# A change to a kernel

A Trainium2 kernel in Tile. Each change is traced through the code before it is run; then its result is given, and at the end why.

## The inputs

From the reference program:

~~~python
D_MODEL = 1024
BATCH = 1
SEQ = 2048
DEPTH = 1
PLE_DIM = 256
EXPAND = 2
D_MIX = EXPAND * D_MODEL
GLA_WIDTH = D_MIX // 2
GLA_HEADS = 4
GLA_KEY_WIDTH = GLA_WIDTH // 2
GLA_HEAD_K = GLA_KEY_WIDTH // GLA_HEADS
GLA_HEAD_V = GLA_WIDTH // GLA_HEADS
GLA_GATE_RANK = 16
GLA_GATE_NORMALIZER = 16.0
GLA_CHUNK = 64
SSD_WIDTH = D_MIX - GLA_WIDTH
SSD_HEAD_DIM = 64
SSD_HEADS = SSD_WIDTH // SSD_HEAD_DIM
SSD_GROUPS = 2
SSD_HEADS_PER_GROUP = SSD_HEADS // SSD_GROUPS
SSD_STATE = 128
SSD_CONV = 4
SSD_CHUNK = 64
SSD_CONV_DIM = SSD_WIDTH + 2 * SSD_GROUPS * SSD_STATE
EPS = 1e-6
SPLIT_SIZES = (GLA_KEY_WIDTH, GLA_KEY_WIDTH, GLA_WIDTH, GLA_WIDTH, GLA_GATE_RANK, SSD_WIDTH, SSD_CONV_DIM, SSD_HEADS)
D_IN_PROJ = sum(SPLIT_SIZES)
kernel_name = 'hymba_gla_ssd_hybrid_block'
_first_inputs = setup_inputs
_narrow_inputs = setup_inputs
~~~

The reference program's inputs, by name, type and shape:

~~~text
x: float32 [1, 2048, 1024]
p: float32 [1, 1, 2048, 256]
norm_w: float32 [1, 1024]
w_in: float32 [1, 1024, 5664]
gla_gate_up: float32 [1, 16, 512]
gla_gate_b: float32 [1, 512]
gla_norm_w: float32 [1, 256]
conv_w: float32 [1, 4, 1536]
conv_b: float32 [1, 1536]
dt_bias: float32 [1, 16]
a_log: float32 [1, 16]
d_skip: float32 [1, 16]
ssd_norm_w: float32 [1, 1024]
w_out: float32 [1, 2048, 1024]
w_pe: float32 [1, 256, 1024]
w_pe_gate: float32 [1, 1024, 1024]
pe_norm_w: float32 [1, 1024]
final_norm_w: float32 [1024]
~~~

## The kernel

This version passes the check below. Parts that the changes do not touch are left out, as marked.

~~~python
from contextlib import ExitStack
import concourse.bass as bass
from concourse import mybir
from concourse._compat import with_exitstack
F32 = mybir.dt.float32
F32R = mybir.dt.float32r
BF16 = mybir.dt.bfloat16
I32 = mybir.dt.int32
AF = mybir.ActivationFunctionType
ALU = mybir.AluOpType
PSUM = bass.MemoryType.PSUM
DRAM = bass.MemoryType.DRAM
P = 128
D = 1024
KT = D // P
TB = 512
NT = TB // P
EPS = 1e-6
GH = 4
SCALE_K = P ** -0.5
C_NW, C_PW, C_FW, C_SW, C_GW, C_D, C_CW, C_CB, C_DTB, C_AL = 0, 8, 16, 24, 32, 34, 42, 90, 102, 118
C_N = 134
M_ID, M_TRI, M_ONE, M_N = 0, 128, 256, 384
SB = {"tmp": 6, "wraw": 2, "whi": 4, "wlo": 4, "rb": 1, "urb": 1, "v": 2, "bc": 2, "sg": 1, "qm": 2, "km": 2, "kn": 1, "st": 2,
      "bt": 1, "ctl": 1, "xs": 1, "cb": 1, "bn": 1, "xd": 2, "xe": 1, "ec": 1, "em": 4, "sq": 1, "lrT": 1}
T_B, T_C, T_XS, T_Z, T_Q, T_K = 0, 2, 4, 12, 20, 24
@with_exitstack
def hybrid_kernel(ctx, tc, x_nat, x_t, p_t, w_t, w_n0, w_n, w_o, w_g, w_p, prm, gup, cst, out):
    nc = tc.nc
    mm = nc.tensor.matmul
    act = nc.scalar.activation
    tt = nc.vector.tensor_tensor
    stt = nc.vector.scalar_tensor_tensor
    NB = x_t.shape[0]
    const = ctx.enter_context(tc.tile_pool(name="const", bufs=1))
    state = ctx.enter_context(tc.tile_pool(name="state", bufs=1))
    big = ctx.enter_context(tc.tile_pool(name="big", bufs=1))
    wp = ctx.enter_context(tc.tile_pool(name="wp", bufs=2))
    sb = ctx.enter_context(tc.tile_pool(name="sb", bufs=2))
    sm = ctx.enter_context(tc.tile_pool(name="sm", bufs=2))
    psd = ctx.enter_context(tc.tile_pool(name="psd", bufs=4, space=PSUM))
    pss = ctx.enter_context(tc.tile_pool(name="pss", bufs=4, space=PSUM))
    dr = ctx.enter_context(tc.tile_pool(name="dr", bufs=2, space=DRAM))
    cf = const.tile([P, M_N], F32, name="cf")
    pr = const.tile([P, C_N], F32, name="pr")
    nc.sync.dma_start(out=pr, in_=prm)
    ht0 = big.tile([P, KT, TB], F32, name="ht", tag="ht")
    raw0 = wp.tile([P, 1152], F32, name="wraw", tag="wraw", bufs=SB["wraw"])
# ... lines 49 to 57 left out
    rst = const.tile([P, TB], BF16, name="rst")
    maski = const.tile([P, P], I32, name="maski")
    eps1 = const.tile([P, 1], F32, name="eps1")
    nc.vector.memset(eps1, EPS)
    eps4 = const.tile([P, 1], F32, name="eps4")
    nc.vector.memset(eps4, 4.0 * EPS)
    aneg = const.tile([P, 16], F32, name="aneg")
    act(out=aneg[:, 0:1], in_=eps1, func=AF.Exp)
    hcw = const.tile([P, 60], F32, name="hcw")
    hgw = const.tile([P, 2], F32, name="hgw")
    gst = const.tile([P, 512], F32R, name="gst")
    def late_consts():
        nc.gpsimd.memset(rst, 1.0)
        nc.gpsimd.memset(rst.rearrange("p (a b) -> p a b", b=P)[:, :, 0:1], 0.0)
        nc.vector.tensor_copy(out=maski, in_=tri)
        nc.vector.tensor_scalar_mul(out=hcw, in0=pr[:, C_CW:C_CW + 60], scalar1=0.5)
        nc.vector.tensor_scalar_mul(out=hgw, in0=pr[:, C_GW:C_GW + 2], scalar1=0.5)
        graw = sb.tile([P, 512], F32, name="graw", tag="tmp", bufs=SB["tmp"])
        nc.sync.dma_start(out=graw, in_=gup)
        nc.scalar.copy(out=gst, in_=graw)
        for r in (32, 96):
            tt(out=gst[r:r + 32], in0=graw[r:r + 32], in1=gst[r:r + 32].bitcast(F32), op=ALU.subtract)
    def first_loads():
        for k in range(4, KT):
            nc.sync.dma_start(out=ht0[:, k, :], in_=x_t[0, :, k, :])
    lrn = state.tile([P, NT, 4, 32], F32, name="lrn")
    nc.gpsimd.memset(lrn, 0.0)
    nc.gpsimd.memset(lrn[:, :, 0:2, 16:17], 1.0)
    am = state.tile([P, NT, P], F32, name="am")
    nc.gpsimd.memset(am, 0.0)
    halo = state.tile([P, 12, 3], F32, name="halo")
    gT = []
    for h in range(GH):
        t = state.tile([P, 256], F32, name=f"gT{h}")
        nc.gpsimd.memset(t, 0.0)
        gT.append(t)
    sS = []
    for g in range(2):
        t = state.tile([P, 512], F32, name=f"sS{g}")
        nc.gpsimd.memset(t, 0.0)
        sS.append(t)
    gD = []
    for h in range(GH):
        t = sm.tile([P, NT + 1], F32, name="gD", tag=f"gD{h}", bufs=2)
        nc.gpsimd.memset(t, 0.0)
        gD.append(t)
    LAST_TAGS = {KT - 4: ("qm", "km", "qm", "km"), KT - 3: ("em", "em", "em", "em")}
    plan = []
    for b in range(NB):
        def natural(src):
            plan.extend((src[i], 1152 if src is w_n0 else 1024, None) for i in range(2))
        def tseq(lst, tags=None):
            plan.extend((s, 1024, tags) for s in lst)
        def oseq(q):
            plan.extend((w_o[q, i], 1024, None) for i in range(4))
        natural(w_n0)
        if b == 0:
            natural(w_n[0])
        tseq([w_t[T_B], w_t[T_C]] + [w_t[T_XS + i] for i in range(2)])
        if b:
            natural(w_n[0])
        tseq([w_t[T_XS + i] for i in range(2, 4)])
        tseq([w_t[T_Q], w_t[T_K]])
        natural(w_n[1])
        tseq([w_t[T_Z + i] for i in range(4)])
        natural(w_n[2])
        tseq([w_t[T_Q + 1], w_t[T_K + 1]])
        tseq([w_t[T_B + 1], w_t[T_C + 1]])
        oseq(2)
        tseq([w_t[T_XS + 4 + i] for i in range(2)])
        natural(w_n[3])
        tseq([w_t[T_XS + 4 + i] for i in range(2, 4)])
        natural(w_n[4])
        tseq([w_t[T_Q + 2], w_t[T_K + 2]])
        oseq(0)
        natural(w_n[5])
        natural(w_n[6])
        tseq([w_t[T_Q + 3], w_t[T_K + 3]])
        tseq([w_t[T_Z + 4 + i] for i in range(4)])
        oseq(1)
        oseq(3)
        for i in range(8):
            if i % 4 == 0:
                tseq([w_p[i // 4]])
            tseq([w_g[i]], LAST_TAGS.get(i) if b == NB - 1 else None)
    ready = []
    cursor = [0]
    def prep_w(raw=None):
        if cursor[0] == len(plan):
            return
        src, n, tags = plan[cursor[0]]
        cursor[0] += 1
        if raw is None:
            raw = wp.tile([P, n], F32, name="wraw", tag="wraw", bufs=SB["wraw"])
# ... lines 152 to 154 left out
        for i in range(2):
            pool, th, tl = (sb, tags[2 * i], tags[2 * i + 1]) if tags else (wp, "whi", "wlo")
            hi = pool.tile([P, hn], F32R, name="whi", tag=th, bufs=SB[th])
            lo = pool.tile([P, hn], F32R, name="wlo", tag=tl, bufs=SB[tl])
            s = raw[:, i * hn:(i + 1) * hn]
            nc.scalar.copy(out=hi, in_=s)
            tt(out=lo, in0=s, in1=hi.bitcast(F32), op=ALU.subtract)
            res.append((hi, lo))
        ready.append(res)
    def take_w():
        while len(ready) < 2 and cursor[0] < len(plan):
            prep_w()
        return ready.pop(0)
    side = []
    def step():
        for g in list(side):
            try:
                next(g)
            except StopIteration:
                side.remove(g)
    def drain(g):
        while g in side:
            step()
    def dense_t(rhi, rlo, n=TB, wt=None):
        ps = psd.tile([P, TB], F32, name="psd")[:, 0:n]
        wt = wt or take_w()
        for i in range(2):
            hi, lo = wt[i]
            for kk in range(4):
                k = 4 * i + kk
                sl = slice(kk * P, (kk + 1) * P)
                mm(out=ps, lhsT=hi[:, sl], rhs=rhi(k), start=(k == 0), stop=False)
                mm(out=ps, lhsT=hi[:, sl], rhs=rlo(k), start=False, stop=False)
                mm(out=ps, lhsT=lo[:, sl], rhs=rhi(k), start=False, stop=(k == KT - 1))
        return ps
    def dense_n(n, ug):
        per = 2 if n == 256 else 1
        banks = [psd.tile([P, TB], F32, name="psd") for _ in range(NT // per)]
        outs = [banks[t // per][:, (t % per) * n:(t % per + 1) * n] for t in range(NT)]
        for i in range(2):
            wt = take_w()
            for t in range(NT):
                for kk in range(4):
                    k = 4 * i + kk
                    hi, lo = wt[kk // 2]
                    sl = slice((kk % 2) * n, (kk % 2 + 1) * n)
                    ts = slice(t * P, (t + 1) * P)
                    first = k == 0 and t % per == 0
                    last = k == KT - 1
                    mm(out=outs[t], lhsT=ug(0, k)[:, ts], rhs=hi[:, sl], start=first, stop=False,
                       skip_group_check=True)
                    mm(out=outs[t], lhsT=ug(0, k)[:, ts], rhs=lo[:, sl], start=False, stop=False,
                       skip_group_check=True)
                    mm(out=outs[t], lhsT=ug(1, k)[:, ts], rhs=hi[:, sl], start=False, stop=last,
                       skip_group_check=True)
            if i == 0:
                step()
        return banks, outs
    def rsqrt_tiny(s, n, scale, eps):
        ms = sm.tile([P, n], F32, name="ms", tag="ms")
        nc.vector.tensor_scalar(out=ms, in0=s, scalar1=scale, scalar2=eps, op0=ALU.mult, op1=ALU.add)
        y = sm.tile([P, n], F32, name="yy", tag="yy")
        sh = sm.tile([P, n], I32, name="sh", tag="sh")
# ... lines 218 to 221 left out
        q = sm.tile([P, n], F32, name="qq", tag="qq")
        c = 0.375 ** 0.5
        tt(out=q, in0=y, in1=y, op=ALU.mult)
        stt(out=q, in0=q, scalar=c, in1=ms, op0=ALU.mult, op1=ALU.mult)
        stt(out=q, in0=q, scalar=-1.25 / c, in1=q, op0=ALU.add, op1=ALU.mult)
        stt(out=y, in0=q, scalar=1.875, in1=y, op0=ALU.add, op1=ALU.mult)
        tt(out=q, in0=y, in1=y, op=ALU.mult)
        stt(out=q, in0=q, scalar=-0.5, in1=ms, op0=ALU.mult, op1=ALU.mult)
        stt(out=y, in0=q, scalar=1.5, in1=y, op0=ALU.add, op1=ALU.mult)
        return y
    def rstd_ln(ps, scale, eps_ap, n=TB, tag="rb"):
        ms = sb.tile([P, n], F32, name="rms", tag="tmp", bufs=SB["tmp"])
        act(out=ms, in_=ps, func=AF.Identity, scale=scale, bias=eps_ap)
        y = sb.tile([P, n], F32, name="rbc", tag=tag, bufs=SB[tag])
        act(out=y, in_=ms, func=AF.Ln)
        act(out=y, in_=y, func=AF.Exp, scale=-0.5)
        q = sb.tile([P, n], F32, name="rq", tag="tmp", bufs=SB["tmp"])
        act(out=q, in_=y, func=AF.Square)
        stt(out=q, in0=q, scalar=-0.5, in1=ms, op0=ALU.mult, op1=ALU.mult)
        stt(out=y, in0=q, scalar=1.5, in1=y, op0=ALU.add, op1=ALU.mult)
        return y
    def sum_bc(*parts, n=TB):
        ps = pss.tile([P, TB], F32, name="pss")[:, 0:n]
        for i, a in enumerate(parts):
            mm(out=ps, lhsT=ones, rhs=a, start=(i == 0), stop=(i == len(parts) - 1))
        return ps
    def rstd_tok(parts, scale, eps, n=TB):
        nt = n // P
        ps = pss.tile([P, TB], F32, name="pss")
        for i, a in enumerate(parts):
            for t in range(nt):
                mm(out=ps[:, t:t + 1], lhsT=a[:, t * P:(t + 1) * P], rhs=ones[:, 0:1],
                   start=(i == 0 and t == 0), stop=(i == len(parts) - 1), skip_group_check=True)
        return rsqrt_tiny(ps[:, 0:nt], nt, scale, eps)
    def bcast_tok(rs, nt=NT):
        dg = sb.tile([P, nt, P], F32, name="dg", tag="tmp", bufs=SB["tmp"])
        for t in range(nt):
            nc.vector.tensor_scalar_mul(out=dg[:, t, :], in0=ident, scalar1=rs[:, t:t + 1])
        return sum_bc(dg.rearrange("p a b -> p (a b)"), n=nt * P)
    class SumSq:
        def __init__(self, eng=None, tag="sq"):
            self.acc = None
            self.tag = tag
            self.eng = eng or nc.gpsimd
        def add(self, src, cs=slice(0, TB), last=False):
            if self.acc is None:
                self.acc = sb.tile([P, TB], F32, name="sq0", tag=self.tag, bufs=SB[self.tag])
                act(out=self.acc, in_=src, func=AF.Square)
                return
            sq = sb.tile([P, cs.stop - cs.start], F32, name="sqt", tag="tmp", bufs=SB["tmp"])
            act(out=sq, in_=src, func=AF.Square)
            if last:
                return (self.acc[:, cs], sq)
            self.eng.tensor_tensor(out=self.acc[:, cs], in0=self.acc[:, cs], in1=sq, op=ALU.add)
    def u_scale_steps(b, res):
        ss = sm.tile([P, NT], F32, name="uss", tag="uss")
        for t in range(NT):
            xn = wp.tile([P, D], F32, name="xn", tag="wraw", bufs=SB["wraw"])
# ... lines 280 to 285 left out
        ps = bcast_tok(rs)
        rb = sb.tile([P, TB], F32, name="urb", tag="urb", bufs=SB["urb"])
        nc.scalar.copy(out=rb, in_=ps)
        res.append(rb)
    def u_steps(b, rb, res, src=None):
        u = big.tile([P, 2, KT, TB], F32R, name="u", tag="u")
        res.append(u)
        for k in range(KT):
            xp = sb.tile([P, TB], F32, name="xp", tag="tmp", bufs=SB["tmp"])
            if src is None:
                nc.sync.dma_start(out=xp, in_=x_t[b, :, k, :])
            stt(out=xp, in0=xp if src is None else src[:, k, :], scalar=pr[:, C_NW + k:C_NW + k + 1], in1=rb, op0=ALU.mult, op1=ALU.mult)
            nc.scalar.copy(out=u[:, 0, k, :], in_=xp)
            eng = nc.gpsimd if src is None or k % 2 else nc.vector
            eng.tensor_tensor(out=u[:, 1, k, :], in0=xp, in1=u[:, 0, k, :].bitcast(F32), op=ALU.subtract)
            yield
    corr = []
    def halo_corr():
        w = hcw[:, 0:48].rearrange("p (c j) -> p c j", j=4)
        c = sm.tile([P, 12, 3], F32, name="corr", tag="corr", bufs=1)
        q = sm.tile([P, 12, 2], F32, name="corq", tag="corq", bufs=1)
        mul = nc.gpsimd.tensor_tensor
        mul(out=c, in0=halo, in1=w[:, :, 0:1].broadcast_to([P, 12, 3]), op=ALU.mult)
        for j in (1, 2):
            n = 3 - j
            mul(out=q[:, :, 0:n], in0=halo[:, :, j:3], in1=w[:, :, j:j + 1].broadcast_to([P, 12, n]), op=ALU.mult)
            mul(out=c[:, :, 0:n], in0=c[:, :, 0:n], in1=q[:, :, 0:n], op=ALU.add)
        corr[:] = [c]
    def conv_silu(ps, cc, dst):
        acc = sb.tile([P, TB], F32, name="acc", tag="tmp", bufs=SB["tmp"])
        w = lambda j: hcw[:, cc * 4 + j:cc * 4 + j + 1]
        act(out=acc, in_=ps, func=AF.Identity, scale=w(3), bias=hcw[:, 48 + cc:49 + cc])
        for j in (2, 1, 0):
            s = 3 - j
            stt(out=acc[:, s:TB], in0=ps[:, 0:TB - s], scalar=w(j), in1=acc[:, s:TB],
                op0=ALU.mult, op1=ALU.add)
        if corr:
            tt(out=acc[:, 0:3], in0=acc[:, 0:3], in1=corr[0][:, cc, :], op=ALU.add)
        nc.vector.tensor_copy(out=halo[:, cc, :], in_=ps[:, TB - 3:TB])
        th = sb.tile([P, TB], F32, name="th", tag="tmp", bufs=SB["tmp"])
        act(out=th, in_=acc, func=AF.Tanh)
        stt(out=dst, in0=th, scalar=1.0, in1=acc, op0=ALU.add, op1=ALU.mult)
    def lr_steps(lrT, dtr, cx):
        lps = pss.tile([P, TB], F32, name="pss")
        for t in range(NT):
            nc.tensor.transpose(out=lps[:, t * P:(t + 1) * P], in_=lrn[:, t].rearrange("p a b -> p (a b)"),
                                identity=ident)
        nc.scalar.copy(out=lrT, in_=lps)
        tt(out=lrT[64:128], in0=lps[64:128], in1=lrT[64:128].bitcast(F32), op=ALU.subtract)
        NS = NT * 16
        flat = lambda a: a.rearrange("p a b -> p (a b)")
        dtf = flat(dtr)
        wk = sb.tile([P, 5, NS], F32, name="wk", tag="tmp", bufs=SB["tmp"])
        e, r, s1, s2, po = (wk[:, i, :] for i in range(5))
        act(out=e, in_=dtf, func=AF.Abs)
        act(out=e, in_=e, func=AF.Exp, scale=-1.0)
        nc.vector.tensor_scalar_add(out=r, in0=e, scalar1=2.0)
        nc.vector.reciprocal(out=r, in_=r)
        tt(out=s1, in0=e, in1=r, op=ALU.mult)
        tt(out=s2, in0=s1, in1=s1, op=ALU.mult)
        nc.vector.tensor_scalar_mul(out=po, in0=s2, scalar1=2.0 / 17)
        for c in (15, 13, 11, 9, 7, 5, 3):
            stt(out=po, in0=po, scalar=2.0 / c, in1=s2, op0=ALU.add, op1=ALU.mult)
        stt(out=po, in0=po, scalar=2.0, in1=s1, op0=ALU.add, op1=ALU.mult)
        dt = sm.tile([P, NT, 16], F32, name="dt", tag="dt", bufs=1)
        stt(out=flat(dt), in0=dtf, scalar=0.0, in1=po, op0=ALU.max, op1=ALU.add)
        dta = sm.tile([P, NT, 16], F32, name="dta", tag="dta", bufs=1)
        tt(out=dta, in0=dt, in1=aneg.unsqueeze(1).broadcast_to([P, NT, 16]), op=ALU.mult)
        yield
        yield
        yield
        yield
        yield
        cps = pss.tile([P, TB], F32, name="pss")
        mm(out=cps[:, 0:NS], lhsT=tri, rhs=flat(dta), start=True, stop=True)
        mm(out=cps[:, NS:2 * NS], lhsT=ones, rhs=flat(dta), start=True, stop=True)
        tps = pss.tile([P, TB], F32, name="pss")
        for t in range(NT):
            mm(out=tps[0:16, t * P:(t + 1) * P], lhsT=dta[:, t, :], rhs=tri, start=True, stop=True)
        ct = sb.tile([P, TB], F32, name="ct", tag="tmp", bufs=SB["tmp"])
        nc.vector.tensor_copy(out=ct[0:16], in_=tps[0:16])
        ect = sb.tile([P, TB], F32, name="ect", tag="tmp", bufs=SB["tmp"])
        act(out=ect[0:16], in_=tps[0:16], func=AF.Exp)
        cd = dr.tile([NT, 16, P], F32, name="cd")
        nc.gpsimd.dma_start(out=cd.rearrange("t h i -> h t i"), in_=ct[0:16].rearrange("h (t i) -> h t i", i=P))
        ecd = dr.tile([NT, 16, P], F32, name="ecd")
        nc.gpsimd.dma_start(out=ecd.rearrange("t h i -> h t i"), in_=ect[0:16].rearrange("h (t i) -> h t i", i=P))
        cum = sm.tile([P, NT, 16], F32, name="cum", tag="cum", bufs=1)
        nc.vector.tensor_copy(out=flat(cum), in_=cps[:, 0:NS])
        elast = sm.tile([P, NT, 16], F32, name="elast", tag="elast", bufs=1)
        act(out=flat(elast), in_=cps[:, NS:2 * NS], func=AF.Exp)
        dte = sm.tile([P, NT, 16], F32, name="dte", tag="dte", bufs=1)
        tt(out=flat(dte), in0=cps[:, NS:2 * NS], in1=flat(cum), op=ALU.subtract)
        act(out=flat(dte), in_=flat(dte), func=AF.Exp)
        cx.update(dt=dt, cum=cum, elast=elast, dte=dte, cd=cd, ecd=ecd)
    def loga_steps(lrT, heads, bcs):
        for h in heads:
            gps = pss.tile([P, TB], F32, name="pss")
            mm(out=gps, lhsT=gst[:, h * P:(h + 1) * P], rhs=lrT, start=True, stop=True)
            e = sb.tile([P, TB], F32, name="ge", tag="tmp", bufs=SB["tmp"])
            act(out=e, in_=gps, func=AF.Abs)
            act(out=e, in_=e, func=AF.Exp, scale=-1.0)
            act(out=e, in_=e, func=AF.Ln, bias=1.0)
            stt(out=e, in0=gps, scalar=0.0, in1=e, op0=ALU.min, op1=ALU.subtract)
            bc = sb.tile([P, NT, P], F32, name="bc", tag="bc", bufs=SB["bc"])
            nc.vector.tensor_tensor_scan(out=bc.rearrange("p a b -> p (a b)"), data0=rst, data1=e,
                                         initial=0.0, op0=ALU.mult, op1=ALU.add)
            bcs[h] = bc
        yield
    def gla_decay(h, bc):
        b63 = sm.tile([P, NT], F32, name="b63", tag="b63")
        nc.vector.tensor_copy(out=b63, in_=bc[:, :, 63])
        gd = sm.tile([P, NT + 1], F32, name="gD", tag=f"gD{h}", bufs=2)
        nc.vector.tensor_copy(out=gd[:, 0:1], in_=gD[h][:, NT:NT + 1])
        tt(out=gd[:, 1:NT + 1], in0=bc[:, :, P - 1], in1=b63, op=ALU.subtract)
        gD[h] = gd
        fs = sm.tile([P, NT], F32, name="fs", tag="fs")
        tt(out=fs, in0=gd[:, 0:NT], in1=b63, op=ALU.add)
        act(out=fs, in_=fs, func=AF.Exp, scale=1.0 / 16)
        tt(out=bc, in0=bc, in1=b63.unsqueeze(2).broadcast_to([P, NT, P]), op=ALU.subtract)
        qm = sb.tile([P, NT, P], F32, name="qm", tag="qm", bufs=SB["qm"])
        km = sb.tile([P, NT, P], F32, name="km", tag="km", bufs=SB["km"])
        act(out=qm, in_=bc, func=AF.Exp, scale=1.0 / 16)
        act(out=km, in_=bc, func=AF.Exp, scale=-1.0 / 16)
        return fs, qm, km
    def gla_steps(h, v, sg, fs, qm, km, mq):
        sps = pss.tile([P, TB], F32, name="pss")
        tps = pss.tile([P, TB], F32, name="pss")
        for t in range(NT):
            mm(out=sps[:, t * P:(t + 1) * P], lhsT=km[:, t, :], rhs=qm[:, t, :], start=True, stop=True)
        nc.vector.copy_predicated(out=am, mask=maski.unsqueeze(1).broadcast_to([P, NT, P]),
                                  data=sps.rearrange("p (a b) -> p a b", b=P))
        for t in range(NT):
            nc.tensor.transpose(out=tps[:, t * P:(t + 1) * P], in_=km[:, t, :], identity=ident)
        kn = sb.tile([P, NT, P], F32, name="kn", tag="kn", bufs=SB["kn"])
        nc.scalar.copy(out=kn.rearrange("p a b -> p (a b)"), in_=tps)
        yield
        ss = sm.tile([P, NT], F32, name="gss", tag="gss")
        rs_in = []
        for i in range(2):
            ops = pss.tile([P, TB], F32, name="pss")
            ups = pss.tile([P, TB], F32, name="pss")
            rs_in.append(ops)
            for j in range(2):
                t = 2 * i + j
                cs = slice(j * 256, (j + 1) * 256)
                mm(out=ups[:, cs], lhsT=kn[:, t, :], rhs=v[:, t, :], start=True, stop=True)
                st = sb.tile([P, 256], F32, name="st", tag="st", bufs=SB["st"])
                act(out=st, in_=gT[h], func=AF.Copy, scale=fs[:, t:t + 1])
                tt(out=gT[h], in0=st, in1=ups[:, cs], op=ALU.add)
                mm(out=ops[:, cs], lhsT=am[:, t, :], rhs=v[:, t, :], start=True, stop=False)
                mm(out=ops[:, cs], lhsT=qm[:, t, :], rhs=st, start=False, stop=True)
                act(out=st, in_=ops[:, cs], func=AF.Square, accum_out=ss[:, t:t + 1])
            if i == 0:
                yield
        rs = rsqrt_tiny(ss, NT, 1.0 / 256, EPS)
        for t in range(NT):
            stt(out=sg[:, t, :], in0=rs_in[t // 2][:, (t % 2) * 256:(t % 2 + 1) * 256],
                scalar=rs[:, t:t + 1], in1=sg[:, t, :], op0=ALU.mult, op1=ALU.mult)
        yield
        for e2 in range(2):
            ps = pss.tile([P, TB], F32, name="pss")
            for t in range(NT):
                nc.tensor.transpose(out=ps[:, t * P:(t + 1) * P], in_=sg[:, t, e2 * P:(e2 + 1) * P],
                                    identity=ident)
            kt = 2 * (h % 2) + e2
            w = hgw[:, e2:e2 + 1]
            act(out=mq[:, 0, kt, :], in_=ps, func=AF.Copy, scale=w)
            stt(out=mq[:, 1, kt, :], in0=ps, scalar=w, in1=mq[:, 0, kt, :].bitcast(F32),
                op0=ALU.mult, op1=ALU.subtract)
            if e2 == 0:
                yield
    def ssd_steps(g, bt, ctl, xs, cx):
        h8 = slice(8 * g, 8 * g + 8)
        S = sS[g]
        S3 = S.rearrange("p (h c) -> p h c", c=64)
        dt, cum, elast, dte, cd, ecd = (cx[n] for n in ("dt", "cum", "elast", "dte", "cd", "ecd"))
        bps = pss.tile([P, TB], F32, name="pss")
        for t in range(NT):
            nc.tensor.transpose(out=bps[:, t * P:(t + 1) * P], in_=bt[:, t, :], identity=ident)
        bn = sb.tile([P, NT, P], F32, name="bn", tag="bn", bufs=SB["bn"])
        nc.scalar.copy(out=bn.rearrange("p a b -> p (a b)"), in_=bps)
        cps = pss.tile([P, TB], F32, name="pss")
        for t in range(NT):
            mm(out=cps[:, t * P:(t + 1) * P], lhsT=bt[:, t, :], rhs=ctl[:, t, :], start=True, stop=True)
        cb = sb.tile([P, NT, P], F32, name="cb", tag="cb", bufs=SB["cb"])
        tt(out=cb, in0=cps.rearrange("p (a b) -> p a b", b=P),
           in1=tri.unsqueeze(1).broadcast_to([P, NT, P]), op=ALU.mult)
        def make_x(t):
            xps = pss.tile([P, TB], F32, name="pss")
            for m in range(4):
                nc.tensor.transpose(out=xps[:, m * P:(m + 1) * P], in_=xs[:, m, t * P:(t + 1) * P], identity=ident)
            xd = sb.tile([P, 8, 64], F32, name="xd", tag="xd", bufs=SB["xd"])
            tt(out=xd, in0=xps.rearrange("p (h c) -> p h c", c=64),
               in1=dt[:, t, h8].unsqueeze(2).broadcast_to([P, 8, 64]), op=ALU.mult)
            xe = sb.tile([P, 8, 64], F32, name="xe", tag="xe", bufs=SB["xe"])
            nc.gpsimd.tensor_tensor(out=xe, in0=xd, in1=dte[:, t, h8].unsqueeze(2).broadcast_to([P, 8, 64]),
                                    op=ALU.mult)
            return xd, xe
        def make_m(t):
            ems = []
            for q in range(2):
                em = sb.tile([P, 4, P], F32, name="em", tag="em", bufs=SB["em"])
# ... lines 489 to 497 left out
            ec = sb.tile([P, 4, P], F32, name="ec", tag="ec", bufs=SB["ec"])
# ... lines 499 to 506 left out
        for t in range(NT):
# ... lines 508 to 510 left out
            ips = pss.tile([P, TB], F32, name="pss")
# ... lines 512 to 514 left out
            nps = pss.tile([P, TB], F32, name="pss")
            mm(out=nps, lhsT=bn[:, t, :], rhs=xe.rearrange("p h c -> p (h c)"), start=True, stop=True)
            yps = pss.tile([P, TB], F32, name="pss")
# ... lines 518 to 529 left out
            if t + 1 < NT:
                nx = make_x(t + 1)
                nm = make_m(t + 1)
                yield
    def ssd_norm_steps(g, xs, sqs, mq):
        yield
        ps = sum_bc(sqs.acc)
        y = rstd_ln(ps, 1.0 / 512, eps4)
        for m in range(4):
            stt(out=xs[:, m, :], in0=xs[:, m, :], scalar=pr[:, C_SW + 4 * g + m:C_SW + 4 * g + m + 1],
                in1=y, op0=ALU.mult, op1=ALU.mult)
            nc.scalar.copy(out=mq[:, 0, m, :], in_=xs[:, m, :])
            tt(out=mq[:, 1, m, :], in0=xs[:, m, :], in1=mq[:, 0, m, :].bitcast(F32), op=ALU.subtract)
    def final_steps(b, ht, parts, cs, deng, pool=()):
        n = cs.stop - cs.start
        if b == NB - 1:
# ... lines 546 to 548 left out
            if pool:
                yf = sb.tile([P, n], F32, name="yf", tag="urb", bufs=SB["urb"])
# ... lines 551 to 565 left out
    def new_mq():
        return big.tile([P, 2, 4, TB], F32R, name="mq", tag="mq", bufs=2)
# ... lines 568 to 572 left out
    def first_split(k):
        w = pr[:, C_NW + k:C_NW + k + 1]
        hi, lo = um[k // 4][:, 0, k % 4, :], um[k // 4][:, 1, k % 4, :]
        act(out=hi, in_=ht0[:, k, :], func=AF.Copy, scale=w)
        stt(out=lo, in0=ht0[:, k, :], scalar=w, in1=hi.bitcast(F32), op0=ALU.mult, op1=ALU.subtract)
# ... lines 578 to 583 left out
    for k in range(4, KT):
        first_split(k)
        usq[k % 2].add(ht0[:, k, :])
        if k == 5:
            prep_w()
            nc.sync.dma_start(out=cf, in_=cst)
    tt(out=usq[0].acc, in0=usq[0].acc, in1=usq[1].acc, op=ALU.add)
    with tc.high_priority():
        rn = rstd_tok((usq[0].acc,), 1.0 / D, EPS)
    def first_u_steps():
        with tc.high_priority():
            rb = bcast_tok(rn)
        act(out=aneg, in_=pr[:, C_AL:C_AL + 16], func=AF.Exp)
        nc.vector.tensor_scalar_mul(out=aneg, in0=aneg, scalar1=-1.0)
        yield from u_steps(0, rb, ures, ht0)
    pending_final = None
    for b in range(NB):
        if b:
            u = ures.pop(0)
        else:
            gu = first_u_steps()
            side.append(gu)
            step()
        ug = lambda s, k: u[:, s, k, :]
        urhi = lambda k: u[:, 0, k, :]
        urlo = lambda k: u[:, 1, k, :]
        if pending_final is not None:
            side.append(pending_final)
        cx = {}
        bcs = {}
        umg = lambda s, k: um[k // 4][:, s, k % 4, :]
        def dense_v(h):
            n = 256 if h else 288
            if b == 0 and h == 0:
                banks, outs = dense_n(n, umg)
            else:
                banks, outs = dense_n(n, ug)
            v = sb.tile([P, NT, 256], F32, name="v", tag="v", bufs=SB["v"])
            if h == 0:
                for t in range(NT):
                    if b:
                        nc.scalar.copy(out=v[:, t, :], in_=outs[t][:, 0:256])
                    else:
                        act(out=v[:, t, :], in_=outs[t][:, 0:256], func=AF.Copy, scale=rn[:, t:t + 1])
            else:
                for i in range(2):
                    nc.scalar.copy(out=v[:, 2 * i:2 * i + 2, :], in_=banks[i].rearrange("p (a b) -> p a b", b=256))
            return v, outs
        def g_unit(un=None, after=None):
            banks, outs = dense_n(256, un or ug)
            if after is not None:
                after()
            sg = sb.tile([P, NT, 256], F32, name="sg", tag="sg", bufs=SB["sg"])
            for i in range(2):
                sl = sg[:, 2 * i:2 * i + 2, :].rearrange("p a b -> p (a b)")
                src = banks[i]
                if un is not None:
                    src = sb.tile([P, TB], F32, name="gx", tag="tmp", bufs=SB["tmp"])
                    for j in range(2):
                        act(out=src[:, j * 256:(j + 1) * 256], in_=outs[2 * i + j], func=AF.Copy,
                            scale=rn[:, 2 * i + j:2 * i + j + 1])
                act(out=sl, in_=src, func=AF.Tanh, scale=0.5)
                stt(out=sl, in0=sl, scalar=1.0, in1=src, op0=ALU.add, op1=ALU.mult)
            return sg
        def gla_units(h, v, mq, sg=None):
            if sg is None:
                sg = g_unit()
                step()
            fs, qm, km = gla_decay(h, bcs[h])
            qf = qm.rearrange("p a b -> p (a b)")
            kf = km.rearrange("p a b -> p (a b)")
            ps = dense_t(urhi, urlo)
            stt(out=qf, in0=ps, scalar=SCALE_K, in1=qf, op0=ALU.mult, op1=ALU.mult)
            step()
            ps = dense_t(urhi, urlo)
            tt(out=kf, in0=ps, in1=kf, op=ALU.mult)
            step()
            gen = gla_steps(h, v, sg, fs, qm, km, mq)
            side.append(gen)
            return gen
        def ssd_units(g, before, between):
            ps = dense_t(urhi, urlo)
            bt = sb.tile([P, NT, P], F32, name="bt", tag="bt", bufs=SB["bt"])
            conv_silu(ps, 8 + g, bt.rearrange("p a b -> p (a b)"))
            step()
            ps = dense_t(urhi, urlo)
            ctl = sb.tile([P, NT, P], F32, name="ctl", tag="ctl", bufs=SB["ctl"])
            conv_silu(ps, 10 + g, ctl.rearrange("p a b -> p (a b)"))
            step()
            before()
            xs = sb.tile([P, 4, TB], F32, name="xs", tag="xs", bufs=SB["xs"])
            for m in range(4):
                ps = dense_t(urhi, urlo)
                conv_silu(ps, 4 * g + m, xs[:, m, :])
                step()
                if m == 1:
                    mid = between()
            gen = ssd_steps(g, bt, ctl, xs, cx)
            side.append(gen)
            return xs, gen, mid
        def z_units(g, xs, mq):
            sqs = SumSq()
            for m in range(4):
                ps = dense_t(urhi, urlo)
                th = sb.tile([P, TB], F32, name="zth", tag="tmp", bufs=SB["tmp"])
                act(out=th, in_=ps, func=AF.Tanh, scale=0.5)
                stt(out=th, in0=th, scalar=1.0, in1=ps, op0=ALU.add, op1=ALU.mult)
                tt(out=xs[:, m, :], in0=xs[:, m, :], in1=th, op=ALU.mult)
                sqs.add(xs[:, m, :])
                step()
            gen = ssd_norm_steps(g, xs, sqs, mq)
            side.append(gen)
            return gen
        def out_proj(ht, mq, done=None):
            for d2 in range(4):
                wt = take_w()
                for i in range(2):
                    d = 2 * d2 + i
                    ps = psd.tile([P, TB], F32, name="psd")
                    hi, lo = wt[i]
                    for k in range(4):
                        sl = slice(k * P, (k + 1) * P)
                        mm(out=ps, lhsT=hi[:, sl], rhs=mq[:, 0, k, :], start=(k == 0), stop=False)
                        mm(out=ps, lhsT=hi[:, sl], rhs=mq[:, 1, k, :], start=False, stop=False)
                        mm(out=ps, lhsT=lo[:, sl], rhs=mq[:, 0, k, :], start=False, stop=(k == 3))
                    tt(out=ht[:, d, :], in0=ht[:, d, :], in1=ps, op=ALU.add)
                    if done is not None:
                        done(d)
                step()
        v0, outs = dense_v(0)
        dtr = sm.tile([P, NT, 16], F32, name="dtr", tag="dtr", bufs=1)
        for t in range(NT):
            nc.vector.tensor_scalar_mul(out=lrn[:, t, :, 0:16],
                                        in0=outs[t][:, 256:272].unsqueeze(1).broadcast_to([P, 4, 16]),
                                        scalar1=1.0 if b else rn[:, t:t + 1])
            stt(out=dtr[:, t, :], in0=outs[t][:, 272:288], scalar=1.0 if b else rn[:, t:t + 1],
                in1=pr[:, C_DTB:C_DTB + 16], op0=ALU.mult, op1=ALU.add)
        step()
        if b == 0:
            late_consts()
            sg0 = g_unit(umg, lambda: drain(gu))
            u = ures.pop(0)
        lrT = sb.tile([P, TB], F32R, name="lrT", tag="lrT", bufs=SB["lrT"])
        ps = dense_t(urhi, urlo)
        bt0 = sb.tile([P, NT, P], F32, name="bt", tag="bt", bufs=SB["bt"])
        conv_silu(ps, 8, bt0.rearrange("p a b -> p (a b)"))
        side.append(lr_steps(lrT, dtr, cx))
        step()
        ps = dense_t(urhi, urlo)
        ctl0 = sb.tile([P, NT, P], F32, name="ctl", tag="ctl", bufs=SB["ctl"])
        conv_silu(ps, 10, ctl0.rearrange("p a b -> p (a b)"))
        step()
        xs = sb.tile([P, 4, TB], F32, name="xs", tag="xs", bufs=SB["xs"])
        for m in range(4):
            ps = dense_t(urhi, urlo)
            conv_silu(ps, m, xs[:, m, :])
            if m == 1:
                side.append(loga_steps(lrT, (0, 1), bcs))
            step()
            if m == 1 and b:
                sg0 = g_unit()
                step()
        gs = ssd_steps(0, bt0, ctl0, xs, cx)
        side.append(gs)
        if b:
            ht = big.tile([P, KT, TB], F32, name="ht", tag="ht")
            nc.sync.dma_start(out=ht, in_=x_t[b])
        else:
            ht = ht0
        mqa = new_mq()
        g0 = gla_units(0, v0, mqa, sg0)
        v1, _ = dense_v(1)
        step()
        drain(gs)
        mqc = new_mq()
        gn = z_units(0, xs, mqc)
        g1 = gla_units(1, v1, mqa)
        def mid_v2():
            drain(g1)
            r = dense_v(2)[0]
            step()
            return r
        def mid_c():
            drain(gn)
            out_proj(ht, mqc)
            side.append(loga_steps(lrT, (2, 3), bcs))
        xs, gs, v2 = ssd_units(1, mid_c, mid_v2)
        mqb = new_mq()
        halo_corr()
        g2 = gla_units(2, v2, mqb)
        out_proj(ht, mqa)
        v3, _ = dense_v(3)
        step()
        g3 = gla_units(3, v3, mqb)
        drain(gs)
        if b + 1 < NB:
            gr = u_scale_steps(b + 1, rbs)
            side.append(gr)
        mqd = new_mq()
        gn = z_units(1, xs, mqd)
        drain(g3)
        if b + 1 < NB:
# ... lines 786 to 788 left out
        if b + 1 < NB:
            gu = u_steps(b + 1, rbs.pop(), ures)
            side.append(gu)
        hw = [None, None]
        hsq = SumSq()
        def h_done(d):
            if d % 4 == 0:
                hw[d // 4] = new_mq()
            hd = ht[:, d, :]
            w = pr[:, C_PW + d:C_PW + d + 1]
            hq = hw[d // 4]
            act(out=hq[:, 0, d % 4, :], in_=hd, func=AF.Copy, scale=w)
            stt(out=hq[:, 1, d % 4, :], in0=hd, scalar=w, in1=hq[:, 0, d % 4, :].bitcast(F32),
                op0=ALU.mult, op1=ALU.subtract)
            hsq.add(hd)
        out_proj(ht, mqd, h_done)
        praw = wp.tile([P, 2 * TB], F32, name="praw", tag="wraw", bufs=SB["wraw"])
        nc.sync.dma_start(out=praw, in_=p_t[b])
        pb = sb.tile([P, 2 * TB], F32R, name="pb", tag="v", bufs=SB["v"])
        nc.scalar.copy(out=pb, in_=praw)
        pl = sb.tile([P, 2 * TB], F32R, name="pl", tag="v", bufs=SB["v"])
        tt(out=pl, in0=praw, in1=pb.bitcast(F32), op=ALU.subtract)
        yh = None
        last = b == NB - 1
        full, h0, h1 = slice(0, TB), slice(0, TB // 2), slice(TB // 2, TB)
        if last:
            jobs = [(d, full) for d in range(KT - 4)] + [(d, hf) for hf in (h0, h1) for d in range(KT - 4, KT)]
        else:
            jobs = [(d, full) for d in range(KT)]
        fsq = SumSq()
        gw = {}
        tails = []
        for d, cs in jobs:
            n = cs.stop - cs.start
            if d % 4 == 0 and cs.start == 0:
                wpe = take_w()
                pp = sb.tile([P, 4, TB], F32, name="pp", tag="xs", bufs=SB["xs"])
                for j in range(4):
                    pps = psd.tile([P, TB], F32, name="psd")
                    for k in range(2):
                        sl = slice(j * P, (j + 1) * P)
                        hi, lo = wpe[k]
                        ks = slice(k * TB, (k + 1) * TB)
                        mm(out=pps, lhsT=hi[:, sl], rhs=pb[:, ks], start=(k == 0), stop=False)
                        mm(out=pps, lhsT=hi[:, sl], rhs=pl[:, ks], start=False, stop=False)
                        mm(out=pps, lhsT=lo[:, sl], rhs=pb[:, ks], start=False, stop=(k == 1))
                    nc.scalar.copy(out=pp[:, j, :], in_=pps)
                if yh is None:
                    yh = rstd_ln(sum_bc(hsq.acc), 1.0 / D, eps1)
                step()
            if d not in gw:
                gw[d] = take_w()
            gps = dense_t(lambda k: hw[k // 4][:, 0, k % 4, cs], lambda k: hw[k // 4][:, 1, k % 4, cs], n, gw[d])
            th = sb.tile([P, n], F32, name="gth", tag="tmp", bufs=SB["tmp"])
            tt(out=th, in0=yh[:, cs], in1=gps, op=ALU.mult)
            act(out=th, in_=th, func=AF.Tanh, scale=0.5)
            stt(out=th, in0=th, scalar=1.0, in1=pp[:, d % 4, cs], op0=ALU.add, op1=ALU.mult)
            stt(out=ht[:, d, cs], in0=th, scalar=0.5, in1=ht[:, d, cs], op0=ALU.mult, op1=ALU.add)
# ... lines 847 to 861 left out
def pack(x, p, norm_w, w_in, gla_gate_up, gla_gate_b, gla_norm_w, conv_w, conv_b, dt_bias, a_log, d_skip,
# ... lines 863 to 868 left out
    T = x.shape[0]
    nb = T // TB
    f = np.float32
    def tchunk(m):
        r, n = m.shape
        return m.reshape(r // P, P, n // P, P).transpose(2, 1, 0, 3)
    def nchunk(m):
        n = m.shape[1]
        return m.reshape(2, 4, P, n).transpose(0, 2, 1, 3).reshape(2, P, 4 * n)
# ... lines 878 to 895 left out
    def cols(a, n):
        return np.asarray(a).reshape(n, P).T
# ... lines 898 to 911 left out
_ORDER = ["x_nat", "x_t", "p_t", "w_t", "w_n0", "w_n", "w_o", "w_g", "w_p", "prm", "gup", "cst"]
def kernel(**inputs):
# ... lines 914 to 920 left out
    for name in _ORDER:
        a = packed[name]
        arrays[name] = a
        args.append(nc.dram_tensor(name, a.shape, mybir.dt.from_np(a.dtype), kind="ExternalInput").ap())
    nb = packed["x_t"].shape[0]
    args.append(nc.dram_tensor("out_t", (nb, P, KT, TB), F32, kind="ExternalOutput").ap())
# ... lines 927 to 932 left out
~~~

## The check

Each version is built for the chip and then run in the instruction-level simulator with its race detector on. The run must end, and the outputs must be finite and agree with the reference within bounds. A version can fail by a data race, a semaphore race, a deadlock, NaN or inf, wrong values, a read of memory that it has not written, or a refusal by the build. The simulator fills memory that was never written with NaN and refuses most reads of bytes that still belong to an earlier tile. Tile gives a tile its slot at its first write; tiles of one tag take their slots in the order in which the code first writes them, while other ready work may be reordered; a deadlock over slots is found when the kernel is built.

## Change 1, to the kernel above

~~~diff
--- before.py
+++ after.py
@@ -21,8 +21,8 @@
 C_NW, C_PW, C_FW, C_SW, C_GW, C_D, C_CW, C_CB, C_DTB, C_AL = 0, 8, 16, 24, 32, 34, 42, 90, 102, 118
 C_N = 134
 M_ID, M_TRI, M_ONE, M_N = 0, 128, 256, 384
-SB = {"tmp": 6, "wraw": 2, "whi": 4, "wlo": 4, "rb": 1, "urb": 1, "v": 2, "bc": 2, "sg": 1, "qm": 2, "km": 2, "kn": 1, "st": 2,
-      "bt": 1, "ctl": 1, "xs": 1, "cb": 1, "bn": 1, "xd": 2, "xe": 1, "ec": 1, "em": 4, "sq": 1, "lrT": 1}
+SB = {"tmp": 6, "wraw": 2, "whi": 4, "wlo": 4, "rb": 1, "urb": 1, "v": 1, "amh": 1, "bc": 2, "sg": 1, "qm": 2, "km": 2, "kn": 1, "st": 2,
+      "bt": 1, "ctl": 1, "xs": 1, "cb": 1, "bn": 1, "xd": 2, "xe": 1, "ec": 1, "em": 3, "sq": 1, "lrT": 1}
 T_B, T_C, T_XS, T_Z, T_Q, T_K = 0, 2, 4, 12, 20, 24
 @with_exitstack
 def hybrid_kernel(ctx, tc, x_nat, x_t, p_t, w_t, w_n0, w_n, w_o, w_g, w_p, prm, gup, cst, out):
@@ -80,11 +80,6 @@
     def first_loads():
         for k in range(4, KT):
             nc.sync.dma_start(out=ht0[:, k, :], in_=x_t[0, :, k, :])
-    lrn = state.tile([P, NT, 4, 32], F32, name="lrn")
-    nc.gpsimd.memset(lrn, 0.0)
-    nc.gpsimd.memset(lrn[:, :, 0:2, 16:17], 1.0)
-    am = state.tile([P, NT, P], F32, name="am")
-    nc.gpsimd.memset(am, 0.0)
     halo = state.tile([P, 12, 3], F32, name="halo")
     gT = []
     for h in range(GH):
@@ -101,7 +96,7 @@
         t = sm.tile([P, NT + 1], F32, name="gD", tag=f"gD{h}", bufs=2)
         nc.gpsimd.memset(t, 0.0)
         gD.append(t)
-    LAST_TAGS = {KT - 4: ("qm", "km", "qm", "km"), KT - 3: ("em", "em", "em", "em")}
+    LAST_TAGS = {KT - 4: ("qm", "km", "qm", "km"), KT - 3: ("em", "em", "em", "amh")}
     plan = []
     for b in range(NB):
         def natural(src):
@@ -117,11 +112,10 @@
         if b:
             natural(w_n[0])
         tseq([w_t[T_XS + i] for i in range(2, 4)])
-        tseq([w_t[T_Q], w_t[T_K]])
+        tseq([w_t[T_Q], w_t[T_K], w_t[T_Q + 1], w_t[T_K + 1]])
+        tseq([w_t[T_Z + i] for i in range(4)])
         natural(w_n[1])
-        tseq([w_t[T_Z + i] for i in range(4)])
         natural(w_n[2])
-        tseq([w_t[T_Q + 1], w_t[T_K + 1]])
         tseq([w_t[T_B + 1], w_t[T_C + 1]])
         oseq(2)
         tseq([w_t[T_XS + 4 + i] for i in range(2)])
@@ -325,7 +319,7 @@
         th = sb.tile([P, TB], F32, name="th", tag="tmp", bufs=SB["tmp"])
         act(out=th, in_=acc, func=AF.Tanh)
         stt(out=dst, in0=th, scalar=1.0, in1=acc, op0=ALU.add, op1=ALU.mult)
-    def lr_steps(lrT, dtr, cx):
+    def lr_steps(lrn, lrT, dtr, cx):
         lps = pss.tile([P, TB], F32, name="pss")
         for t in range(NT):
             nc.tensor.transpose(out=lps[:, t * P:(t + 1) * P], in_=lrn[:, t].rearrange("p a b -> p (a b)"),
@@ -408,17 +402,28 @@
         act(out=qm, in_=bc, func=AF.Exp, scale=1.0 / 16)
         act(out=km, in_=bc, func=AF.Exp, scale=-1.0 / 16)
         return fs, qm, km
+    def split3(ps, a, v, t, stop):
+        mm(out=ps, lhsT=a[:, 0, t, :], rhs=v[:, 0, t, :], start=True, stop=False)
+        mm(out=ps, lhsT=a[:, 0, t, :], rhs=v[:, 1, t, :], start=False, stop=False)
+        mm(out=ps, lhsT=a[:, 1, t, :], rhs=v[:, 0, t, :], start=False, stop=stop)
     def gla_steps(h, v, sg, fs, qm, km, mq):
         sps = pss.tile([P, TB], F32, name="pss")
         tps = pss.tile([P, TB], F32, name="pss")
         for t in range(NT):
             mm(out=sps[:, t * P:(t + 1) * P], lhsT=km[:, t, :], rhs=qm[:, t, :], start=True, stop=True)
+        am = sb.tile([P, NT, P], F32, name="am", tag="tmp", bufs=SB["tmp"])
+        nc.gpsimd.memset(am, 0.0)
         nc.vector.copy_predicated(out=am, mask=maski.unsqueeze(1).broadcast_to([P, NT, P]),
                                   data=sps.rearrange("p (a b) -> p a b", b=P))
+        amh = sb.tile([P, 2, NT, P], F32R, name="amh", tag="amh", bufs=SB["amh"])
+        nc.scalar.copy(out=amh[:, 0], in_=am)
+        tt(out=amh[:, 1], in0=am, in1=amh[:, 0].bitcast(F32), op=ALU.subtract)
         for t in range(NT):
             nc.tensor.transpose(out=tps[:, t * P:(t + 1) * P], in_=km[:, t, :], identity=ident)
-        kn = sb.tile([P, NT, P], F32, name="kn", tag="kn", bufs=SB["kn"])
-        nc.scalar.copy(out=kn.rearrange("p a b -> p (a b)"), in_=tps)
+        kn = sb.tile([P, 2, NT, P], F32R, name="kn", tag="kn", bufs=SB["kn"])
+        tp3 = tps.rearrange("p (a b) -> p a b", b=P)
+        nc.scalar.copy(out=kn[:, 0], in_=tp3)
+        tt(out=kn[:, 1], in0=tp3, in1=kn[:, 0].bitcast(F32), op=ALU.subtract)
         yield
         ss = sm.tile([P, NT], F32, name="gss", tag="gss")
         rs_in = []
@@ -429,11 +434,11 @@
             for j in range(2):
                 t = 2 * i + j
                 cs = slice(j * 256, (j + 1) * 256)
-                mm(out=ups[:, cs], lhsT=kn[:, t, :], rhs=v[:, t, :], start=True, stop=True)
+                split3(ups[:, cs], kn, v, t, True)
                 st = sb.tile([P, 256], F32, name="st", tag="st", bufs=SB["st"])
                 act(out=st, in_=gT[h], func=AF.Copy, scale=fs[:, t:t + 1])
                 tt(out=gT[h], in0=st, in1=ups[:, cs], op=ALU.add)
-                mm(out=ops[:, cs], lhsT=am[:, t, :], rhs=v[:, t, :], start=True, stop=False)
+                split3(ops[:, cs], amh, v, t, False)
                 mm(out=ops[:, cs], lhsT=qm[:, t, :], rhs=st, start=False, stop=True)
                 act(out=st, in_=ops[:, cs], func=AF.Square, accum_out=ss[:, t:t + 1])
             if i == 0:
@@ -618,16 +623,20 @@
                 banks, outs = dense_n(n, umg)
             else:
                 banks, outs = dense_n(n, ug)
-            v = sb.tile([P, NT, 256], F32, name="v", tag="v", bufs=SB["v"])
+            v = sb.tile([P, 2, NT, 256], F32R, name="v", tag="v", bufs=SB["v"])
             if h == 0:
                 for t in range(NT):
-                    if b:
-                        nc.scalar.copy(out=v[:, t, :], in_=outs[t][:, 0:256])
-                    else:
-                        act(out=v[:, t, :], in_=outs[t][:, 0:256], func=AF.Copy, scale=rn[:, t:t + 1])
+                    r = 1.0 if b else rn[:, t:t + 1]
+                    ps = outs[t][:, 0:256]
+                    act(out=v[:, 0, t, :], in_=ps, func=AF.Copy, scale=r)
+                    stt(out=v[:, 1, t, :], in0=ps, scalar=r, in1=v[:, 0, t, :].bitcast(F32),
+                        op0=ALU.mult, op1=ALU.subtract)
             else:
                 for i in range(2):
-                    nc.scalar.copy(out=v[:, 2 * i:2 * i + 2, :], in_=banks[i].rearrange("p (a b) -> p a b", b=256))
+                    ps = banks[i].rearrange("p (a b) -> p a b", b=256)
+                    hi = v[:, 0, 2 * i:2 * i + 2, :]
+                    nc.scalar.copy(out=hi, in_=ps)
+                    tt(out=v[:, 1, 2 * i:2 * i + 2, :], in0=ps, in1=hi.bitcast(F32), op=ALU.subtract)
             return v, outs
         def g_unit(un=None, after=None):
             banks, outs = dense_n(256, un or ug)
@@ -645,10 +654,7 @@
                 act(out=sl, in_=src, func=AF.Tanh, scale=0.5)
                 stt(out=sl, in0=sl, scalar=1.0, in1=src, op0=ALU.add, op1=ALU.mult)
             return sg
-        def gla_units(h, v, mq, sg=None):
-            if sg is None:
-                sg = g_unit()
-                step()
+        def qk_units(h):
             fs, qm, km = gla_decay(h, bcs[h])
             qf = qm.rearrange("p a b -> p (a b)")
             kf = km.rearrange("p a b -> p (a b)")
@@ -658,7 +664,12 @@
             ps = dense_t(urhi, urlo)
             tt(out=kf, in0=ps, in1=kf, op=ALU.mult)
             step()
-            gen = gla_steps(h, v, sg, fs, qm, km, mq)
+            return fs, qm, km
+        def gla_units(h, v, mq, sg=None, fqk=None):
+            if sg is None:
+                sg = g_unit()
+                step()
+            gen = gla_steps(h, v, sg, *(fqk or qk_units(h)), mq)
             side.append(gen)
             return gen
         def ssd_units(g, before, between):
@@ -710,6 +721,9 @@
                     if done is not None:
                         done(d)
                 step()
+        lrn = sb.tile([P, NT, 4, 32], F32, name="lrn", tag="tmp", bufs=SB["tmp"])
+        nc.gpsimd.memset(lrn, 0.0)
+        nc.gpsimd.memset(lrn[:, :, 0:2, 16:17], 1.0)
         v0, outs = dense_v(0)
         dtr = sm.tile([P, NT, 16], F32, name="dtr", tag="dtr", bufs=1)
         for t in range(NT):
@@ -727,7 +741,7 @@
         ps = dense_t(urhi, urlo)
         bt0 = sb.tile([P, NT, P], F32, name="bt", tag="bt", bufs=SB["bt"])
         conv_silu(ps, 8, bt0.rearrange("p a b -> p (a b)"))
-        side.append(lr_steps(lrT, dtr, cx))
+        side.append(lr_steps(lrn, lrT, dtr, cx))
         step()
         ps = dense_t(urhi, urlo)
         ctl0 = sb.tile([P, NT, P], F32, name="ctl", tag="ctl", bufs=SB["ctl"])
@@ -752,12 +766,13 @@
             ht = ht0
         mqa = new_mq()
         g0 = gla_units(0, v0, mqa, sg0)
-        v1, _ = dense_v(1)
-        step()
+        fqk = qk_units(1)
         drain(gs)
         mqc = new_mq()
         gn = z_units(0, xs, mqc)
-        g1 = gla_units(1, v1, mqa)
+        v1, _ = dense_v(1)
+        step()
+        g1 = gla_units(1, v1, mqa, None, fqk)
         def mid_v2():
             drain(g1)
             r = dense_v(2)[0]
@@ -804,9 +819,9 @@
         out_proj(ht, mqd, h_done)
         praw = wp.tile([P, 2 * TB], F32, name="praw", tag="wraw", bufs=SB["wraw"])
         nc.sync.dma_start(out=praw, in_=p_t[b])
-        pb = sb.tile([P, 2 * TB], F32R, name="pb", tag="v", bufs=SB["v"])
+        pbl = sb.tile([P, 2, 2 * TB], F32R, name="pbl", tag="v", bufs=SB["v"])
+        pb, pl = pbl[:, 0], pbl[:, 1]
         nc.scalar.copy(out=pb, in_=praw)
-        pl = sb.tile([P, 2 * TB], F32R, name="pl", tag="v", bufs=SB["v"])
         tt(out=pl, in0=praw, in1=pb.bitcast(F32), op=ALU.subtract)
         yh = None
         last = b == NB - 1
~~~

### Trace

1. Hunks in order.
   - `SB`: `v` 2→1, new `amh` 1, `em` 4→3.
   - State tiles `lrn` and `am` go.
   - `LAST_TAGS[KT-3]` ends in `amh`.
   - `plan`: Q1/K1 now follow Q0/K0, and the Z tiles precede `w_n[1]`.
   - `lr_steps` takes `lrn`.
   - `split3` is new. `gla_steps` gets `am` in `tmp`, `amh` and `kn` as [P,2,4,128] F32R.
   - `v` becomes [P,2,4,256] F32R.
   - `qk_units` is split out of `gla_units`.
   - `lrn` is a `tmp` tile per block.
   - Head 1: q/k first, then z, then v1.
   - `pb`, `pl` become halves of `pbl`.

2. Space per partition. `v` was 2×4096 and is now 1×8192. `amh` adds 4096 and `kn` adds 2048. `em` gives back 2048, `lrn` 4·4·32·4 = 2048, `am` 2048. Net change is 0 bytes. `pbl` is 2·1024·4 = 8192, the size of the `v` slot. The weight tile in tag `amh` is 512·4 = 2048 and fits in 4096.

3. Does the weight stream still match its takers? In block 0: `dense_v(0)` takes `w_n0`, `g_unit` takes `w_n[0]`, then B, C, XS0..3. `gla_units(0, v0, mqa, sg0)` has `sg` given, so it takes Q0, K0. `qk_units(1)` takes Q1, K1. `z_units(0)` takes Z0..3. `dense_v(1)` takes two halves of `w_n[1]`. `gla_units(1, v1, mqa, None, fqk)` runs `g_unit` (`w_n[2]`) and skips `qk_units`, since `fqk` is a non-empty tuple. `ssd_units(1)` takes B1, C1, then `mid_c` takes `oseq(2)`. Heads 2 and 3 evaluate `g_unit` before `qk_units(h)`, as planned. For b≥1 `w_n[0]` sits after XS1, where `if m == 1 and b` takes it. Every entry lands.

4. `v` has one slot. Is every read of the old tile emitted before the next first write? The generator `gla_steps` emits its last read of `v` in its third `next`. g0 gets two steps in `qk_units(1)`, two in `drain(gs)` and its last in `z_units`, so it finishes (five in all) before `dense_v(1)`. v2: `mid_v2` starts with `drain(g1)`. v3: g2 gets four steps in `out_proj(ht, mqa)` and one inside `dense_n`, before v3 is written. `pbl`: `drain(g3)` comes earlier. The next block's v0 follows all jobs that read `pb` and `pl`. Each release hangs only on earlier work, so no cycle forms.

5. q/k of head 1 now exist while g0 runs. `qm`, `km` have 2 slots each; `fs` comes from `sm` with 2; `bc` has 2, with heads 2 and 3 allocated in `mid_c` or later. g0 ends before g2 asks for a third `qm`, and g1 ends before g3 does. `bcs[1]` is filled by `loga_steps(lrT, (0, 1), bcs)`, stepped at m==1, well before `gla_decay(1, ...)`.

6. `amh` and `kn` are single. Their last reads are also in the third `next`; the following head starts its generator after the previous one has ended: g1 after g0, g2 after `drain(g1)`, and g3 after five steps of g2. That closes the reuse.

7. Could three `em` slots jam? `make_m` writes two per t, and `nm = make_m(t + 1)` stands at the end of the trip. Lines 489-529 are partly left out, so the exact consumers are unseen; the printed placement puts the next pair after the y work of trip t. In that case at most three slots need never be exceeded, since the older pair's release depends on earlier code. At the end, `w_g[5]` takes three `em` and one `amh`: exactly 3 and 1, held through both halves. No `em` or `amh` user follows in the last block, as `drain(gs)` and `drain(g3)` precede.

8. `lrn` in `tmp`: who writes it before the transposes? Two GpSimd memsets cover everything and set column 16 of groups 0 and 1 to 1.0; then `tensor_scalar_mul(out=lrn[:, t, :, 0:16], ...)` fills the rest. The contents equal the old state tile's.

9. Can `lrn` starve `tmp`? It lives until the first `next` of `lr_steps`. In block 0 more than six `tmp` tiles come between: the remaining `xp`, `graw`, two `gx`, `acc`, `th`. The transposes read `lrn` and `ident`; they do not depend on `dense_t`, `u` or those `xp`. With slots taken from whichever are free, five remain, and these tiles are short-lived: `xp` one at a time, `gx` one per bank, `acc` with `th`. They recycle through five. A strict rotation would bring `lrn`'s slot round; slots come from a free pool, so this stays a residual risk. For b≥1 the tmp use of `final_steps` is left out, and the printed `yf` choice uses `urb`.

10. `am` in `tmp`: `nc.gpsimd.memset(am, 0.0)` writes all 512 columns in SBUF, then `copy_predicated` fills the masked ones; so the unmasked half is zero rather than NaN. Its release follows the `amh` writes, which need only earlier matmuls. GpSimd touches no PSUM here.

11. Operands. `kn[:, 1]` is made by VectorE from PSUM `tp3` and one SBUF input, which keeps to the one-PSUM-input limit in the Trainium skill's "PSUM — Partial Sum Buffer". The same holds for both forms of `v[:, 1]`. ScalarE and VectorE both read `tps` and `outs[t]`, but the VectorE op needs ScalarE's hi half, so those reads are ordered. Shapes agree: `tp3` [P,4,128], `ps` [P,2,256]. F32R operands are written as F32R, in the weight tiles' pattern.

12. Accumulation. In `ops`, `split3(..., False)` issues start then two adds, and `mm(out=ops[:, cs], lhsT=qm[:, t, :], rhs=st, start=False, stop=True)` closes. Does the j=1 start spoil j=0? The skill page on PSUM says a start clears bits over the bank and not data; the j=0 group has closed by then and `Square` reads data only. `ups` is another bank. Mixing F32R and F32 matmuls in one group is new; the Trainium skill does not say it is barred, and each writes fp32 to PSUM. hi·hi + hi·lo + lo·hi drops only lo·lo, the same scheme as the dense products, so precision holds.

13. `mq`, 2 slots: mqa is first written by g0 before mqc's writer `gn` is appended. mqb is written after `out_proj(ht, mqc)`, mqd after `out_proj(ht, mqa)`. `out_proj(ht, mqa)` comes after `drain(g1)`, so both halves are filled.

14. Weighing: no certain fault was found. The riskiest new access is the long-held `lrn` in `tmp`, closed by the five other slots; next is the single `v` slot, closed by `drain(gs)`, `z_units` and `drain(g1)`. The forecast is that this version passes; if it fails, a slot deadlock at build is likeliest.

Verdict before the run: it passes the check (chance of passing: 83 in 100).

### Result

The version passed the check.

## Why change 1 passed

A near version deadlocked:

~~~text
DeadlockException: Deadlock detected!
Tile wlo_17600 (needed by I-17602, InstTensorTensor from kernel.py::155) is waiting for a slot of tag 'em' of pool 'sb' (bufs=3); all of that tag's slots are held by whi_17595, whi_17599, wlo_17596.
Tile psd_17806 (needed by I-17807, InstMatmult from kernel.py::180) is waiting for a slot of tag 'psd' (without tag= or offset=, a tile's tag is its name) of pool 'psd' (bufs=4); all of that tag's slots are held by psd_17646, psd_17689, psd_17722, psd_17754.
If the tiles on a line above must be live at the same time, raise bufs= for their tag or give some of them another tag.
  line 942, in kernel: with tile.TileContext(nc) as tc:
~~~

From that version to this one:

~~~diff
--- before.py
+++ after.py
@@ -97,5 +97,5 @@
         nc.gpsimd.memset(t, 0.0)
         gD.append(t)
-    LAST_TAGS = {KT - 4: ("qm", "km", "qm", "km"), KT - 3: ("em", "em", "em", "em")}
+    LAST_TAGS = {KT - 4: ("qm", "km", "qm", "km"), KT - 3: ("em", "em", "em", "amh")}
     plan = []
     for b in range(NB):
~~~

The easiest place to break is the last block's gate weights. `prep_w` makes two `whi` and two `wlo` tiles per weight. `LAST_TAGS` sends the four for `w_g[5]` to borrowed `sb` tags, and the change leaves `em` with 3 slots. `("em", "em", "em", "amh")` asks for exactly 3 of `em` and the single `amh` slot. An `amh` slot is 2·4·128·4 = 4096 bytes per partition, enough for the weight's 2048. The earlier `em` and `amh` users have been emitted by then: `drain(gs)` and `drain(g3)` come first.

The near version kept four `em` entries. Its message shows the fourth, `wlo_17600`, waiting while `whi_17595`, `wlo_17596` and `whi_17599` hold all three slots. `gw[d] = take_w()` keeps the weight for both halves, and `dense_t` needs the missing low tile to finish, so `whi_17599` cannot be released first. The `psd_17806` wait is likely a link of the same cycle: the second half's `dense_t` is the last reader of `whi_17595` and `wlo_17596` and needs a `psd` slot, and the VectorE work that empties the PSUM tiles is likely behind the missing tile.

The deciding rule, tiles live together must not outnumber their tag's slots, is stated in the message; the code gives the count. The other changed lifetimes also close, such as the one-slot `v` with `drain(g1)` ahead of `mid_v2`'s dense work.

The trace in hindsight. The forecast was right. Step 7 decided it: "exactly 3 and 1, held through both halves". The recount agrees: key `KT - 3` is 5, and the four tiles of `w_g[5]` take three `em` slots and one `amh`. Step 2's net change of 0 bytes, step 3's weight order and step 4's third `next` also hold on recount. Step 7's view of `make_m` and `ssd_steps` rested on left-out lines; the pass settles that three `em` slots suffice for the build. Step 9 leaned on short lifetimes and on the unseen `final_steps`; the pass settles that `lrn` in `tmp` does not deadlock. Step 12's mix of F32R and F32 matmuls in one group passed the check; no chip run is shown. Step 14 ranked `lrn` and `v` as riskiest and left out the weight tiles, where the near version broke.

To carry over. When a change lowers a tag's `bufs`, count every borrower of that tag, including tags chosen through a table such as `LAST_TAGS`, and compare the tiles that must be live together with the new count.
